# A change to a kernel

A Trainium2 kernel in Tile. Each change is traced through the code before it is run; then its result is given, and at the end why.

## The inputs

From the reference program:

~~~python
D_MODEL = 1024
BATCH = 1
SEQ = 256
DEPTH = 2
GRID_W = 64
CTX_LEN = 256
D_MIX = D_MODEL
BRANCH = D_MIX // 4
HEAD_DIM = 64
BRANCH_HEADS = BRANCH // HEAD_DIM
SSD_HEADS = BRANCH_HEADS
SSD_GROUPS = 2
SSD_STATE = 128
SSD_BC = SSD_GROUPS * SSD_STATE
SSD_CONV = 5
SSD_CONV_CH = BRANCH + 2 * SSD_BC
SSD_CHUNK = 2 * GRID_W
GM_CHUNK = 2 * GRID_W
GM_HEADS = BRANCH_HEADS
GM_HEAD_DIM = BRANCH // GM_HEADS
SC_CONV = 3
CF_CONV = 31
D_FF = 2816
N_EXPERTS = 8
TOP_K = 2
E_FF = 3584
N_DENSE = (DEPTH + 1) // 2
N_MOE = DEPTH // 2
IN_WIDTHS = (SSD_CONV_CH, 2 * SSD_HEADS, BRANCH, 2 * BRANCH, 3 * BRANCH, 2 * BRANCH)
IN_COLS = sum(IN_WIDTHS)
IN_SPLITS = tuple(int(s) for s in np.cumsum(IN_WIDTHS)[:-1])
SSD_CTX_COLS = SSD_CONV_CH + 2 * SSD_HEADS
kernel_name = 'hybrid_ssd_gmlp_conv_moe_dit'
~~~

The reference program's inputs, by name, type and shape:

~~~text
x: float32 [1, 256, 1024]
c: float32 [1, 1024]
ctx: float32 [1, 256, 1024]
c_ctx: float32 [1024]
mod_w: float32 [2, 1024, 6144]
mod_b: float32 [2, 6144]
norm1_g: float32 [2, 1024]
norm2_g: float32 [2, 1024]
w_in: float32 [2, 1024, 2824]
w_out: float32 [2, 1024, 1024]
ssd_conv_w: float32 [2, 5, 768]
ssd_conv_b: float32 [2, 768]
ssd_dt_bias: float32 [2, 2, 4]
ssd_a_log: float32 [2, 2, 4]
ssd_d: float32 [2, 4]
ssd_norm_g: float32 [2, 256]
gm_norm_g: float32 [2, 256]
gm_norm_b: float32 [2, 256]
gm_ws: float32 [2, 4, 128, 128]
gm_bs: float32 [2, 4, 128]
sc_conv_w: float32 [2, 3, 256]
cf_conv_w: float32 [2, 31, 256]
cf_conv_b: float32 [2, 256]
cf_norm_g: float32 [2, 256]
cf_norm_b: float32 [2, 256]
ffn_w1: float32 [1, 1024, 2816]
ffn_w3: float32 [1, 1024, 2816]
ffn_w2: float32 [1, 2816, 1024]
moe_router: float32 [1, 1024, 8]
moe_w1: float32 [1, 8, 1024, 3584]
moe_w3: float32 [1, 8, 1024, 3584]
moe_w2: float32 [1, 8, 3584, 1024]
final_norm_g: float32 [1024]
~~~

## The kernel

This version passes the check below. Parts that the changes do not touch are left out, as marked.

~~~python
from contextlib import ExitStack
import numpy as np
import concourse.bass as bass
import concourse.tile as tile
from concourse import mybir
from concourse.masks import make_identity
F32 = mybir.dt.float32
F32R = mybir.dt.float32r
BF16 = mybir.dt.bfloat16
I32 = mybir.dt.int32
AF = mybir.ActivationFunctionType
ALU = mybir.AluOpType
AX = mybir.AxisListType
PSUM = bass.MemoryType.PSUM
D = 1024
KB = 8
NEG = -1.0e30
DFF_CH = 11
EFF_CH = 7
NE = 8
CAP = 128
_P = {}
# ... lines 23 to 28 left out
NPAR = _n
_XBC, _DT, _Z, _U, _V, _GB, _GC, _XI, _CA, _CG = 0, 768, 776, 1032, 1288, 1544, 1800, 2056, 2312, 2568
WIN_UNITS = {"cf0": (_CA, _CG), "cf1": (_CA + 128, _CG + 128), "xs": (_XBC, _XBC + 128),
             "B": (_XBC + 256, _XBC + 384), "C": (_XBC + 512, _XBC + 640), "u": (_U, _U + 128),
             "z": (_Z, _Z + 128), "sc0": (_GC, _XI), "sc1": (_GB, _GC + 128), "sc2": (_XI + 128, _GB + 128)}
WIN_ORDER = list(WIN_UNITS)
MIX_ORDER = (4, 5, 0, 1, 2, 3, 6, 7)
K_CF, K_GM, K_SC, K_SSD = 6, 4, 0, 2
class Net:
    def __init__(self, tc, d, dump=None):
        self.tc, self.nc, self.d = tc, tc.nc, d
        self.dump = dump or {}
        self.uid = 0
        self.late, self.late1, self.npe = 800, 400, 15
        self.ahead = 5000
        self.sp, self.nt1, self.ndg = (6000, 6000), 6, 3
        self.order = ("vdt xbc cf z sc gm cf_end", "vdt cf xbc z sc gm cf_end")
        self.pins = (False, False)
        self.nraw, self.rpri = 10, 8000
        self.gstep, self.gfrom = 1, 1
        self.g, self.rowp, self.gb4 = {}, 8000, (1, 2)
        self.kact, self.nnorm = [(1, 4, 7)] * 3, 0
        self.mpin = 2
        self.mdve, self.dlate = (1, 1, 1), 0
        self.f1, self.ff = 2, [0] + [3] * 9 + [0]
    def nm(self, s):
        self.uid += 1
        return f"{s}_{self.uid}"
    def dbg(self, key, src):
        if key in self.dump:
            self.nc.sync.dma_start(self.d[self.dump[key]], src)
    def t2(self, shape=(128, 512), dt=F32, tag="t2"):
        return self.T.tile(list(shape), dt, tag=tag, name=self.nm(tag))
    def b4(self, shape=(128, 1024)):
        return self.T.tile(list(shape), F32, tag="b4", name=self.nm("b4"))
    def bank(self, shape=(128, 512), tag="mm"):
        return self.ps.tile(list(shape), F32, tag=tag, name=self.nm(tag))
    def small(self, n, tag):
        return self.S.tile([128, n], F32, tag=tag, name=self.nm(tag))
    def load_raw(self, src, n=2048, tag="raw"):
        if tag == "raw":
            pool, bufs = self.R[self.nload % len(self.R)]
            self.nload += 1
        else:
            pool, bufs = self.W, 1
        raw = pool.tile([128, self.wcols if tag == "raw" else n], F32, tag=tag, name=self.nm(tag), bufs=bufs)
        self.nc.sync.dma_start(raw[:, :n], src)
        return raw
    def split_unit(self, src, n=2048):
        if self.pre:
            return self.pre.pop(0)
        with self.tc.high_priority(offset=self.ahead):
            return self.split(self.load_raw(src, n), n, self.W)
    def split(self, raw, n, pool):
        nc = self.nc
        h, parts, wd = n // 2, [], 1056 if pool is self.W1 else 1024
        for j in range(2):
            s1 = pool.tile([128, wd], F32R, tag="s1", name=self.nm("s1"), bufs=4)
            s2 = pool.tile([128, wd], F32R, tag="s2", name=self.nm("s2"), bufs=4)
            r = raw[:, h * j:h * j + h]
            nc.scalar.copy(s1[:, :h], r)
            nc.vector.tensor_tensor(s2[:, :h], r, s1[:, :h].bitcast(F32), op=ALU.subtract)
            parts.append((s1, s2))
        def cols(a, b):
            s1, s2 = parts[a // h]
            return s1[:, a % h:a % h + b - a], s2[:, a % h:a % h + b - a]
        return cols
    def mm3(self, out, a, b, first, last):
        mm = self.nc.tensor.matmul
        mm(out, a[0], b[0], start=first, stop=False)
        mm(out, a[0], b[1], start=False, stop=False)
        mm(out, a[1], b[0], start=False, stop=last)
    def constants(self, tmp):
        nc, C = self.nc, self.C
        self.ident = C.tile([128, 128], F32, name="ident")
        make_identity(nc, self.ident)
        ones = C.tile([128, 128], F32, name="ones")
        nc.vector.memset(ones, 1.0)
        self.ones = ones
        zer = tmp.tile([128, 128], F32, name="zer")
        nc.vector.memset(zer, 0.0)
        C1 = self.C1
        def tri(name, src, fill, pattern, mult, op, C=C1):
            t = C.tile([128, 128], F32, name=name)
            nc.gpsimd.affine_select(out=t, in_=src, compare_op=op, fill=fill, base=0,
                                    pattern=[[pattern, 128]], channel_multiplier=mult)
            return t
# ... lines 116 to 118 left out
        self.mskf, self.mskb, self.identb = (C1.tile([128, 128], BF16, name=n) for n in ("mskf", "mskb", "identb"))
# ... lines 120 to 122 left out
        self.mhalf = C.tile([128, 4], F32, name="mhalf")
        nc.vector.memset(self.mhalf, -0.5)
    def par(self, l):
        p = self.C1.tile([128, NPAR], F32, tag="par", name=self.nm("par"))
        self.nc.scalar.dma_start(p, self.d["par"][l])
        return {k: p[:, a:b] for k, (a, b) in _P.items()}
    def rsqrt(self, out, var, eps, n, scale=1.0):
        self.nc.vector.tensor_scalar(out, var, scale, eps, op0=ALU.mult, op1=ALU.add)
        self.nc.gpsimd.tensor_tensor(out, out, self.mhalf[:, :n], op=ALU.pow)
    def mod_bank(self, l, b):
# ... lines 133 to 138 left out
        for k in range(8):
            if l == 0 and b == 0 and k < 6:
                if k % 2 == 0:
                    two = (self.XM if k == 4 else self.X).tile([128, 2, 2048], F32, tag=("X1", "X2", "mix")[k // 2],
                                                                name=self.nm("mraw"))
                raw = two[:, k % 2]
                nc.sync.dma_start(raw, self.d["mod_w"][l, b, k])
            else:
                raw = self.load_raw(self.d["mod_w"][l, b, k], tag="raw" if l == 0 and b == 0 and k == 7 else "mraw")
            for g in range(4):
                m = nc.tensor.matmul(ps[32 * g:32 * g + 32, :], self.cs[:, k], raw[:, 512 * g:512 * g + 512],
                                     start=False, stop=(k == 7), tile_position=(0, 32 * g))
                if g == 0 and self.pin:
                    self.tc.keep_in_program_order(m)
            yield
        self.mod_row(b, ps)
        yield
    def mod_bank_dve(self, b):
# ... lines 157 to 159 left out
        for v in vs:
            acc[v] = [self.F.tile([128, 1024], F32, tag=f"ma{j}", name=self.nm("ma"), bufs=1) for j in range(2)] if v == 0 \
                else [self.b4() for j in range(2)]
        for k in range(8):
            raw = self.load_raw(self.d["mod_w"][1, b, k], tag="mraw")
            with self.tc.high_priority(offset=-self.dlate):
                for v in vs:
                    c = self.cs[:, k, v:v + 1]
                    for j in range(2):
                        w = raw[:, 1024 * j:1024 * j + 1024]
                        if k == 0:
                            m = nc.vector.tensor_scalar(acc[v][j], w, c, None, op0=ALU.mult)
                        else:
                            m = nc.vector.scalar_tensor_tensor(acc[v][j], w, c, acc[v][j], op0=ALU.mult, op1=ALU.add)
                        if self.mpin > 1 or (self.mpin == 1 and k == 0):
                            self.tc.keep_in_program_order(m)
            yield
# ... lines 177 to 183 left out
                nc.tensor.matmul(o, self.sel[:, v], acc[v][g // 2][:, 512 * (g % 2):512 * (g % 2) + 512],
                                 start=False, stop=(v == vs[-1]), tile_position=(0, 32 * g))
        self.mod_row(b, ps)
        yield
    def mod_row(self, b, ps):
        nc = self.nc
        row = (self.C if b == 2 else self.C1).tile([128, 512], F32, tag=f"mrow{b}", name=self.nm("mrow"))
        nc.scalar.copy(row, ps)
        gs = ((0, 1, 2, 3), (2, 3), (0, 1))[b]
        pt = self.bank((128, 4, 128), tag="mod")
        for q in range(4):
            nc.tensor.transpose(pt[:, q], row[:, 128 * q:128 * q + 128], self.ident)
        for g in gs:
            i = 2 * b + g // 2
            nc.vector.tensor_copy(self.modc_next[:, i, :, 4 * (g % 2):4 * (g % 2) + 4],
                                  pt[:, :, 32 * g:32 * g + 2].rearrange("p q v -> p v q"))
        self.mrow_next[b] = row
    def gate(self, row, g0, v):
        out = self.b4()
        for j in range(2):
            r = 32 * (g0 + j) + v
            ps = self.bank(tag="mod")
            self.nc.tensor.matmul(ps, self.ident[:, r:r + 1].to_broadcast([128, 128]), row, start=True, stop=True)
            self.nc.scalar.copy(out[:, 512 * j:512 * j + 512], ps)
        return out
    def mod_coef(self, ng, i_sc, tag):
        A = (self.C if tag == "A2" else self.C1).tile([128, 2, 8], F32, tag=tag, name=self.nm(tag))
        self.nc.vector.scalar_tensor_tensor(A, self.modc[:, i_sc], 1.0, ng[:, None, :].to_broadcast([128, 2, 8]),
                                            op0=ALU.add, op1=ALU.mult)
        return A
    def sq(self, ss, t, q, src):
        self.nc.scalar.activation(self.t2()[:, :src.shape[1]], src, AF.Square, accum_out=ss[:, t, q:q + 1])
    def rms(self, ss, t):
        r = self.small(1, "rstd")
        self.nc.vector.tensor_reduce(r, ss[:, t], axis=AX.X, op=ALU.add)
        self.rsqrt(r, r, 1e-6, 1, scale=1.0 / D)
        return r
    def rms_diag(self, ss, t):
        if t == 2:
            self.gt = self.b4() if self.nnorm in self.gb4 else self.t2()
        self.g[t] = self.gt[:, 128 * t:128 * t + 128]
        self.nc.vector.tensor_scalar(self.g[t], self.ident, self.rms(ss, t), None, op0=ALU.mult)
    def norm_mod(self, rows, A, i_sh):
        nc = self.nc
        X1 = self.X.tile([128, 8, 512], F32R, tag="X1", name=self.nm("X1"))
        X2 = self.X.tile([128, 8, 512], F32R, tag="X2", name=self.nm("X2"))
        kact = self.kact[self.nnorm]
        self.nnorm += 1
        for v in (1, 0):
            s = slice(256 * v, 256 * v + 256)
            for k in range(8):
                pt = self.bank((128, 256))
                for j in range(2):
                    nc.tensor.matmul(pt[:, 128 * j:128 * j + 128], rows[2 * v + j][:, 128 * k:128 * k + 128], self.g[2 * v + j],
                                     start=True, stop=True)
                h = self.t2((128, 256), tag="t1")
                sh, sc = self.modc[:, i_sh, v, k:k + 1], A[:, v, k:k + 1]
                nc.scalar.activation(X1[:, k, s], pt, AF.Identity, bias=sh, scale=sc)
# ... lines 242 to 247 left out
    def proj_cm(self, w, blk, X, s):
        ps = self.bank()
        for k in range(8):
            c = 256 * k + 128 * blk
            self.mm3(ps[:, s], w(c, c + 128), (X[0][:, k, s], X[1][:, k, s]), k == 0, k == 7)
        return ps
    def proj_tm(self, w, n, X, t):
        ps = self.bank()
        ts = slice(128 * t, 128 * t + 128)
        for k in range(8):
            self.mm3(ps[:, :n], (X[0][:, k, ts], X[1][:, k, ts]), w(n * k, n * k + n), k == 0, k == 7)
        return ps
    def win_unit(self, l, name):
        return self.split_unit(self.d["w_in"][l, WIN_ORDER.index(name)])
    def seqs(self, ap, n):
        return ap.rearrange("p (s t) -> p s t", t=256)[:, :n]
    def conv(self, acc, src, w, bias, n, centre=True, skip=()):
# ... lines 265 to 277 left out
    def centre(self, acc, src, w, bias, n):
        c = w.shape[1] // 2
        if bias is None:
            self.nc.scalar.activation(self.seqs(acc, n), self.seqs(src, n), AF.Copy, scale=w[:, c:c + 1])
        else:
            self.nc.scalar.activation(self.seqs(acc, n), self.seqs(src, n), AF.Identity, scale=w[:, c:c + 1], bias=bias)
    def layer_norm(self, out, src, n):
        nc = self.nc
        mv = self.small(8, "mv").rearrange("p (t c) -> p t c", c=2)
        for j in range(n):
            st = self.small(6, "bn")
            nc.vector.bn_stats(st, src[j])
            nc.vector.bn_aggr(mv[:, j], st)
        r = self.small(4, "rstd4")
        self.rsqrt(r[:, :n], mv[:, :n, 1], 1e-5, n)
        for j in range(n):
            nc.vector.tensor_scalar(out[j], src[j], mv[:, j, 0:1], r[:, j:j + 1], op0=ALU.subtract, op1=ALU.mult)
    def mixer(self, l, X, p, fill):
        nc = self.nc
        full = l == 0
        nt = 4 if full else 2
        ns = nt // 2
        NT = 128 * nt
        sx = slice(0, NT)
        mix = self.XM.tile([128, 8, 512], F32, tag="mix", name=self.nm("mix"))
        st = dict(l=l, X=X, p=p, mix=mix, nt=nt, ns=ns, sx=sx, fill=fill)
        for part in self.order[l].split():
            getattr(self, "mx_" + part)(st)
        return mix
    def mx_vdt(self, st):
        nc, p, nt = self.nc, st["p"], st["nt"]
        w = self.split_unit(self.d["w_vdt"][st["l"]], 2112)
        v = st["v"] = self.b4((128, 4, 256))
        dtr = self.small(32, "dtr").rearrange("p (t c) -> p t c", c=8)
        for t in (2, 3, 0, 1):
# ... lines 313 to 317 left out
        with self.tc.high_priority(offset=self.sp[st["l"]]):
            self.ssd_dt(dtr, p)
            if st["ns"] == 1:
                st["E"] = {(t, r): self.ssd_decay(t, r, self.M.tile([128, 4, 128], F32, tag="E", name=self.nm("E")))
                           for t in range(nt) for r in range(2)}
        st["fill"](self.f1 if st["l"] else 2)
    def mx_xbc(self, st):
        nc, p, ns, l = self.nc, st["p"], st["ns"], st["l"]
        bc = st["bc"] = self.M.tile([128, 2, 512], F32, tag="bc", name=self.nm("bc"))
        cc = st["cc"] = self.M.tile([128, 2, 256 * ns], F32, tag="cc", name=self.nm("cc"))
        xbc = [self.t2(), self.t2()] + [bc[:, j] for j in range(2)] + [cc[:, j] for j in range(2)]
        for i, name in enumerate(("xs", "B", "C")):
            w = self.win_unit(l, name)
            n2 = 2 if name != "C" else ns
            for j in range(2):
                b = 2 * i + j
                s = slice(0, 256 * n2)
                ps = self.proj_cm(w, j, st["X"], s)
                raw, acc = self.t2(), self.t2()
                cw, cb = p["xw"][:, 5 * b:5 * b + 5], p["xb"][:, b:b + 1]
                nc.scalar.copy(raw[:, s], ps[:, s])
                self.centre(acc, ps, cw, cb, n2)
                self.conv(acc, raw, cw, cb, n2, centre=False)
                nc.scalar.activation(xbc[b][:, s], acc[:, s], AF.Silu)
            st["fill"](self.f1 if st["l"] else 2)
        with self.tc.high_priority(offset=self.sp[l]):
            self.ssd_states(xbc, p, ns)
    def mx_cf(self, st):
        nc, p, ns, sx, l = self.nc, st["p"], st["ns"], st["sx"], st["l"]
        NT = 256 * ns
        st["cv"] = cvs = []
        for j in range(2):
# ... lines 350 to 352 left out
            sg, ga = self.t2(), self.M.tile([128, NT], F32, tag="ga", name=self.nm("ga"))
            nc.scalar.activation(sg[:, sx], cg[:, sx], AF.Sigmoid)
            nc.vector.tensor_tensor(ga, ca[:, sx], sg[:, sx], op=ALU.mult)
            cv = self.M.tile([128, NT], F32, tag="cv", name=self.nm("cv"))
            cw, cb = p["cfw"][:, 31 * j:31 * j + 31], p["cfb"][:, j:j + 1]
            pe = [] if l == 0 else [t for t in range(31) if t != 15][:self.npe]
            if pe:
                ps = self.bank((128, 256), tag="sm")
                for i, t in enumerate([15] + pe):
                    o = t - 15
                    lo, hi = max(0, -o), 256 - max(0, o)
                    dg = self.M.tile([128, 128], F32, tag="dg", name=self.nm("dg"))
                    nc.scalar.activation(dg, self.ident, AF.Copy, scale=cw[:, t:t + 1])
                    nc.tensor.matmul(ps[:, lo:hi], dg, ga[:, lo + o:hi + o], start=(i == 0), stop=(i == len(pe)))
                nc.scalar.activation(cv, ps, AF.Identity, bias=cb)
                with self.tc.high_priority(offset=-self.late1):
# ... lines 369 to 374 left out
    def mx_z(self, st):
        nc, nt = self.nc, st["nt"]
        w = self.win_unit(st["l"], "z")
        zs = st["zs"] = self.b4((128, 4, 256))
        for t in range(nt):
            ps = self.proj_tm(w, 256, st["X"], t)
            nc.scalar.activation(zs[:, t], ps[:, :256], AF.Silu)
        st["fill"](self.f1 if st["l"] else 2)
        with self.tc.high_priority(offset=self.sp[st["l"]]):
            self.ssd_y(st)
    def mx_sc(self, st):
        nc, p, ns, sx, mix = self.nc, st["p"], st["ns"], st["sx"], st["mix"]
        gcs, accs = [None] * 2, [None] * 2
        if ns == 1:
            own = self.b4((128, 4, 256))
        tile = lambda i: own[:, i] if ns == 1 else self.t2()
        plan = {"sc0": (("gc", 0), ("xi", 0)), "sc1": (("gb", 0), ("gc", 1)), "sc2": (("xi", 1), ("gb", 1))}
        for name, blocks in plan.items():
# ... lines 393 to 405 left out
    def mx_gm(self, st):
        nc, p, nt, sx, mix, v = self.nc, st["p"], st["nt"], st["sx"], st["mix"], st["v"]
        w = self.win_unit(st["l"], "u")
        u = self.b4((128, 2, 512))
        for t in range(nt):
            nc.scalar.activation(v[:, t], v[:, t], AF.Gelu_apprx_tanh)
# ... lines 412 to 418 left out
        for j in range(2):
            ps = self.bank((128, 4, 128))
            for t in range(nt):
                for hh in range(2):
                    h = 2 * j + hh
                    nc.tensor.matmul(ps[64 * hh:64 * hh + 64, t], v[:, t, 64 * h:64 * h + 64],
                                     p["ws"][:, 128 * h:128 * h + 128], start=True, stop=True,
                                     tile_position=(0, 64 * hh))
            sb = self.t2((128, 4, 128))
            nc.vector.tensor_tensor(sb[:, :nt], ps[:, :nt],
                                    p["bs"][:, 128 * j:128 * j + 128][:, None, :].to_broadcast([128, nt, 128]),
# ... lines 430 to 432 left out
    def mx_cf_end(self, st):
        nc, p, nt, sx = self.nc, st["p"], st["nt"], st["sx"]
        cn = []
        for t in range(nt):
            pt = self.bank()
            for j in range(2):
                nc.tensor.transpose(pt[:, 128 * j:128 * j + 128], st["cv"][j][:, 128 * t:128 * t + 128], self.ident)
            c = self.t2((128, 256), tag="t1")
            nc.scalar.copy(c, pt[:, :256])
            cn.append(c)
# ... lines 443 to 449 left out
    def ssd_dt(self, dtr, p):
        nc = self.nc
        S = lambda tag: self.small(32, tag).rearrange("p (t c) -> p t c", c=8)
        e, z, q, s, dt = S("d_e"), S("d_z"), S("d_q"), S("d_s"), S("d_dt")
        V = nc.vector
# ... lines 455 to 483 left out
    def ssd_states(self, xbc, p, ns):
# ... lines 485 to 487 left out
        for t in order:
            pt = self.bank((128, 4, 128), tag="sm")
            for b in range(4):
                nc.tensor.transpose(pt[:, b], xbc[b][:, 128 * t:128 * t + 128], self.ident)
            xs = self.t2((128, 4, 64), tag="t1")
            tokb = tb[t] = self.t2((128, 2, 128), tag="t1")
            nc.scalar.copy(xs.rearrange("p h c -> p (h c)"), pt[:, 0:2].rearrange("p b c -> p (b c)"))
            nc.scalar.copy(tokb, pt[:, 2:4])
            if t < 2 * ns:
                xdt = self.M.tile([128, 2, 4, 64], F32, tag="xdt", name=self.nm("xdt"))
            else:
                xdt = self.t2((128, 2, 4, 64))
            dt = self.dt[:, t].rearrange("p (r h) -> p r h", r=2)
            de = self.de[:, t].rearrange("p (r h) -> p r h", r=2)
            nc.vector.tensor_tensor(xdt, xs[:, None].to_broadcast([128, 2, 4, 64]),
                                    dt[:, :, :, None].to_broadcast([128, 2, 4, 64]), op=ALU.mult)
            xdd = xd[t] = self.t2((128, 2, 4, 64))
            nc.vector.tensor_tensor(xdd, xdt, de[:, :, :, None].to_broadcast([128, 2, 4, 64]), op=ALU.mult)
            if t < 2 * ns:
                self.dx[t] = self.M.tile([128, 4, 64], F32, tag="dx", name=self.nm("dx"))
                nc.vector.tensor_tensor(self.dx[t], xs, p["sd"][:, :, None].to_broadcast([128, 4, 64]), op=ALU.mult)
            self.xdt[t] = xdt
        for t in order:
# ... lines 511 to 513 left out
            s = st[t] = self.M.tile([128, 2, 4, 64], F32, tag="st", name=self.nm("st"))
            for r in range(2):
                nc.scalar.copy(s[:, r].rearrange("p (g h) c -> p g h c", g=2), ps[:, :, r])
        def step(ent, t, r):
            for h in range(4):
                nc.vector.scalar_tensor_tensor(st[t][:, r, h], ent[:, h], self.cd[:, t, 4 * r + h:4 * r + h + 1],
                                               st[t][:, r, h], op0=ALU.mult, op1=ALU.add)
            return st[t][:, r]
# ... lines 522 to 530 left out
    def ssd_decay(self, t, r, E):
        nc = self.nc
        pf = self.bank((128, 4, 128), tag="sm")
        for h in range(4):
            c = 4 * r + h
            nc.tensor.matmul(pf[:, h], self.dta[:, t, c:c + 1].to_broadcast([128, 128]),
                             self.U if r == 0 else self.L, start=True, stop=False)
            nc.tensor.matmul(pf[:, h], self.identb, self.mskf if r == 0 else self.mskb, start=False, stop=True)
        for h in range(4):
            c = 4 * r + h
            nc.scalar.activation(E[:, h], pf[:, h], AF.Exp, bias=self.nf[:, t, c:c + 1])
        return E
    def ssd_y(self, st):
# ... lines 544 to 547 left out
        def inner(t):
# ... lines 549 to 553 left out
            for r in range(2):
                E = st["E"][t, r] if "E" in st else self.ssd_decay(t, r, self.t2((128, 4, 128)))
# ... lines 556 to 559 left out
            for h in range(4):
                for r in range(2):
                    nc.tensor.matmul(py[:, h], Ms[r][:, h], self.xdt[t][:, r, h], start=(r == 0), stop=(r == 1))
            y = self.t2((128, 4, 64), tag="t1")
            nc.vector.tensor_tensor(y, self.dx[t], py, op=ALU.add)
            ys.append(y)
        def outer(t):
            ts = slice(128 * t, 128 * t + 128)
            y = ys[t]
            rs = [r for r in range(2) if self.ent[t, r] is not None]
            po = self.bank((128, 2, 4, 64), tag="sm")
            for r in rs:
                for g in range(2):
                    nc.tensor.matmul(po[:, r, 2 * g:2 * g + 2], cc[:, g, ts], self.ent[t, r][:, 2 * g:2 * g + 2],
                                     start=True, stop=True)
            off = self.t2((128, 2, 4, 64))
            r0, nr = rs[0], len(rs)
            ef = self.ef[:, t].rearrange("p (r h) -> p r h", r=2)
            nc.vector.tensor_tensor(off[:, r0:r0 + nr], po[:, r0:r0 + nr],
# ... lines 579 to 582 left out
            nc.vector.tensor_tensor(yf, yf, zs[:, t], op=ALU.mult)
            junk = self.t2((128, 256), tag="t1")
            nc.scalar.activation(junk, yf, AF.Square, accum_out=ss[:, t:t + 1])
        if ns == 1:
# ... lines 587 to 602 left out
    def out_proj(self, l, mix, gates, tts, ss, begin=None, done=None):
        nc = self.nc
        n = len(tts)
        s = slice(0, 128 * n)
        X1 = self.X.tile([128, 8, 512], F32R, tag="X1", name=self.nm("X1"))
        if n == 4:
            X2 = self.X.tile([128, 8, 512], F32R, tag="X2", name=self.nm("X2"))
# ... lines 610 to 616 left out
        for cb in range(4):
            w = self.split_unit(self.d["w_out"][l, cb])
            c = slice(256 * cb, 256 * cb + 256)
            for t in tts:
                ps = self.proj_tm(w, 256, (X1, X2), t)
                with self.tc.high_priority(offset=self.rowp if cb == 3 else 0):
                    self.add_gated(t, c, ps[:, :256], gates[t // 2])
                    self.sq(ss, t, cb, self.res[t][:, c])
                    if cb == 3 and not done:
                        self.rms_diag(ss, t)
                if done:
                    done(cb, t)
    def add_gated(self, t, c, src, gate):
        nc = self.nc
        tmp = self.t2((128, 512), tag="t2")[:, :c.stop - c.start]
        nc.vector.tensor_tensor(tmp, src, gate[:, c], op=ALU.mult)
        nc.vector.tensor_tensor(self.res[t][:, c], self.res[t][:, c], tmp, op=ALU.add)
    def ffn(self, X, acc, gates, ss, fill):
# ... lines 635 to 661 left out
        for c in range(DFF_CH):
            if c == DFF_CH - 1:
                second(c - 1, prev)
            G1 = self.F.tile([128, 2, 512], F32R, tag="G1", name=self.nm("G1"))
            G2 = self.F.tile([128, 2, 512], F32R, tag="G2", name=self.nm("G2"))
            w1 = self.split_unit(self.d["f_w1"][c])
            w3 = self.split_unit(self.d["f_w3"][c])
            for b in range(2):
                s = self.t2()
                for hs in (slice(256, 512), slice(0, 256)) if c == 0 else (sx,):
                    p1 = self.proj_cm(w1, b, X, hs)
                    nc.scalar.activation(s[:, hs], p1[:, hs], AF.Silu)
                    p3 = self.proj_cm(w3, b, X, hs)
                    nc.vector.tensor_tensor(s[:, hs], s[:, hs], p3[:, hs], op=ALU.mult)
                nc.scalar.copy(G1[:, b], s)
                nc.vector.tensor_tensor(G2[:, b], s, G1[:, b].bitcast(F32), op=ALU.subtract)
            if prev is not None and c < DFF_CH - 1:
                second(c - 1, prev)
            prev = (G1, G2)
            fill(self.ff[c])
        second(DFF_CH - 1, prev)
    def route(self):
        nc, E = self.nc, self.E
        V = nc.vector
        T = lambda nm, *sh: E.tile([128, 2, 8, *sh], F32, name=nm)
        lg, sel, oh1, oh2 = self.lg, T("sel"), T("oh1"), T("oh2")
        tie = T("tie")
        big = E.tile([128, 3, 2, 8, 8], F32, tag="Y1", name="big", bufs=1)
        low, gt, ge = (big[:, i] for i in range(3))
        nc.gpsimd.iota(tie, pattern=[[0, 2], [-1, 8]], base=8, channel_multiplier=0, allow_small_or_imprecise_dtypes=True)
        nc.gpsimd.iota(low, pattern=[[0, 2], [1, 8], [-1, 8]], base=0, channel_multiplier=0,
                       allow_small_or_imprecise_dtypes=True)
        V.tensor_scalar(low, low, 0.0, None, op0=ALU.is_gt)
        rank = T("rank")
        mine = lg[:, :, :, None].to_broadcast([128, 2, 8, 8])
        for t in range(2):
            mine = lg[:, t, :, None].to_broadcast([128, 8, 8])
            other = lg[:, t, None, :].to_broadcast([128, 8, 8])
            V.tensor_tensor(gt[:, t], other, mine, op=ALU.is_gt)
            V.tensor_tensor(ge[:, t], other, mine, op=ALU.is_equal)
        V.tensor_tensor(ge, ge, low, op=ALU.mult)
        V.tensor_tensor(gt, gt, ge, op=ALU.add)
        V.tensor_reduce(rank, gt, axis=AX.X, op=ALU.add)
        V.tensor_scalar(sel, rank, 1.5, None, op0=ALU.is_lt)
        m = E.tile([128, 4, 2], F32, name="mx")
        pr = E.tile([128, 2, 2], F32, name="pr")
        comb, tmp = T("comb"), T("tmp")
        bc = lambda a: a[:, :, None].to_broadcast([128, 2, 8])
        def weights():
            V.tensor_scalar(oh1, rank, 0.5, None, op0=ALU.is_lt)
# ... lines 712 to 732 left out
        pos = E.tile([128, 3, 8], F32, name="pos")
        V.tensor_copy(pos, pp)
        iot = E.tile([128, 128], F32, name="iot")
        nc.gpsimd.iota(iot, pattern=[[1, 128]], base=0, channel_multiplier=0, allow_small_or_imprecise_dtypes=True)
        self.comb, self.sel, self.pos, self.iot, self.tie, self.tmp = comb, sel, pos, iot, tie, tmp
        cnt = E.tile([128, 1], F32, name="cnt")
        V.tensor_reduce(cnt, pos[:, 2], axis=AX.X, op=ALU.max)
        cnti = E.tile([128, 1], I32, name="cnti")
# ... lines 741 to 743 left out
    def one_hot(self, P, pos, sel):
        for t in range(2):
            self.nc.vector.tensor_scalar(P[:, t], self.iot, pos[:, t], sel[:, t], op0=ALU.is_equal, op1=ALU.mult)
    def gather(self, Ps, XEs, PTs):
        nc = self.nc
        n = len(XEs)
        for k in range(8):
            pg = self.bank((128, n, 128), tag="sm")
            for s, H in enumerate(self.H):
                for t in range(2):
                    nc.tensor.matmul(pg, H[:, t, 128 * k:128 * k + 128], Ps[:, t], start=(s == t == 0), stop=(s == t == 1))
            A, sh = self.mA[:, k:k + 1], self.msh[:, k:k + 1]
            h = self.t2((128, n, 128))
            nc.vector.tensor_scalar(h, pg, A, sh, op0=ALU.mult, op1=ALU.add)
            for i in range(n):
                x = XEs[i][:, 0, k]
                nc.scalar.activation(x, pg[:, i], AF.Identity, bias=sh, scale=A)
                nc.vector.tensor_tensor(XEs[i][:, 1, k], h[:, i], x.bitcast(F32), op=ALU.subtract)
            yield
        for i in range(n):
            pt = self.bank((128, 2, 128), tag="sm")
            for t in range(2):
                nc.tensor.transpose(pt[:, t], Ps[:, t, i].bitcast(F32), self.ident)
            nc.scalar.copy(PTs[i], pt)
    def xe_tile(self):
        return self.E.tile([128, 2, 8, 128], F32R, tag="XE", name=self.nm("XE"), bufs=3)
    def pt_tile(self):
        return self.E.tile([128, 2, 128], F32R, tag="PT", name=self.nm("PT"), bufs=3)
    def moe_first(self, src, XE, c, aside=lambda: None):
        nc = self.nc
        hs = []
        for name in ("m_w1", "m_w3"):
            ps = self.bank(tag="mm")
            for kh in range(2):
                w = self.split_unit(src(name, c, kh))
                for kk in range(4):
                    k = 4 * kh + kk
                    self.mm3(ps, (XE[:, 0, k], XE[:, 1, k]), w(512 * kk, 512 * kk + 512), k == 0, k == 7)
                aside()
            hs.append(ps)
        g = self.t2()
        nc.scalar.activation(g, hs[0], AF.Silu)
        nc.vector.tensor_tensor(g, g, hs[1], op=ALU.mult)
        return g
    def moe_second(self, src, c, g, y):
        nc, E = self.nc, self.E
        pt = self.bank((128, 4, 128), tag="sm")
        for j in range(4):
            nc.tensor.transpose(pt[:, j], g[:, 128 * j:128 * j + 128], self.ident)
        G1 = E.tile([128, 4, 128], F32R, tag="G1", name=self.nm("G1"), bufs=2)
        G2 = E.tile([128, 4, 128], F32R, tag="G2", name=self.nm("G2"), bufs=2)
        nc.scalar.copy(G1, pt)
        nc.vector.tensor_tensor(G2, pt, G1.bitcast(F32), op=ALU.subtract)
        for hb in range(2):
            w = self.split_unit(src("m_w2", c, hb))
            for b in range(2):
                j = 2 * hb + b
                for hf in range(2):
                    o = 1024 * b + 512 * hf
                    self.mm3(y[hf], (G1[:, j], G2[:, j]), w(o, o + 512), c == 0 and j == 0, c == EFF_CH - 1 and j == 3)
    def scatter(self, PT, y, cmb):
        nc, E = self.nc, self.E
        Y1 = E.tile([128, 1024], F32R, tag="Y1", name=self.nm("Y1"), bufs=1)
        Y2 = E.tile([128, 1024], F32R, tag="Y2", name=self.nm("Y2"), bufs=1)
        for hf in range(2):
            s = slice(512 * hf, 512 * hf + 512)
            yg = self.t2()
            nc.vector.tensor_tensor(yg, y[hf], self.g2[:, s], op=ALU.mult)
            nc.scalar.copy(Y1[:, s], yg)
            nc.vector.tensor_tensor(Y2[:, s], yg, Y1[:, s].bitcast(F32), op=ALU.subtract)
        yield
        for t in range(2):
            for hf in range(2):
                s = slice(512 * hf, 512 * hf + 512)
                ps = self.bank(tag="mm")
                nc.tensor.matmul(ps, PT[:, t], Y1[:, s], start=True, stop=False)
                nc.tensor.matmul(ps, PT[:, t], Y2[:, s], start=False, stop=True)
                a = self.res[t][:, s]
                nc.vector.scalar_tensor_tensor(a, ps, cmb[:, t], a, op0=ALU.mult, op1=ALU.add)
    def ys(self):
        return [self.bank(tag=f"y{hf}") for hf in range(2)]
    def moe(self):
        nc, E = self.nc, self.E
        XE, PT = {}, {}
        def gather(e0):
            P = E.tile([128, 2, 2, 128], F32R, tag="P", name=self.nm("P"), bufs=1)
            for i in range(2):
                e = e0 + i
                self.one_hot(P[:, :, i], self.pos[:, :, e:e + 1], self.sel[:, :, e:e + 1])
                XE[e], PT[e] = self.xe_tile(), self.pt_tile()
            yield from self.gather(P, [XE[e0], XE[e0 + 1]], [PT[e0], PT[e0 + 1]])
        def run(gen, n=1000):
            for _ in range(n):
                if next(gen, self) is self:
                    break
        pend, side, late = None, iter(()), iter(())
        run(gather(0))
        self.weights()
        for e in range(NE):
            src = lambda name, c, i, e=e: self.d[name][e, c, i]
            for c in range(EFF_CH):
                if e == 0 and c == 2:
                    self.g2 = self.gate(self.mrow[2], 2, 0)
                    self.fg = self.b4()
                    nc.scalar.dma_start(self.fg, self.d["fng"])
                g = self.moe_first(src, XE[e], c, lambda: run(side, self.gstep))
                run(late)
                if pend is not None:
                    late = self.moe_finish(*pend, PT)
                    run(late, 1)
                if c == 0:
                    y = self.ys()
                pend = (e, src, c, g, y)
                if c == self.gfrom and e % 2 == 1 and e + 1 < NE:
                    side = gather(e + 1)
        run(self.moe_finish(*pend, PT))
    def moe_finish(self, e, src, c, g, y, PT):
        self.moe_second(src, c, g, y)
        if c == EFF_CH - 1:
            yield from self.scatter(PT[e], y, self.comb[:, :, e:e + 1])
    def moe_rest(self):
        nc, E, V = self.nc, self.E, self.nc.vector
        cur = E.tile([128, 1], F32, name="cur")
        V.memset(cur, 8.0)
        self.final()
        with self.tc.If(self.most > CAP):
            with self.tc.For_i(0, NE, 1) as e:
                oh = E.tile([128, 2, 8], F32, tag="r_oh", name="r_oh")
                V.tensor_scalar(oh, self.tie, cur, None, op0=ALU.is_equal)
                got = []
                for name, a in (("pos", self.pos[:, :2]), ("sel", self.sel), ("comb", self.comb)):
                    q = self.tmp
                    r = E.tile([128, 2, 1], F32, tag="r_" + name, name="r_" + name)
# ... lines 877 to 881 left out
                P = E.tile([128, 2, 1, 128], F32R, tag="P", name="r_P", bufs=1)
                self.one_hot(P[:, :, 0], pos, sel)
                XE, PT = self.xe_tile(), self.pt_tile()
                for _ in self.gather(P, [XE], [PT]):
                    pass
                src = lambda name, c, i: self.d[name][bass.ds(e, 1), c, i].rearrange("a p c -> (a p) c")
                y = self.ys()
                for c in range(EFF_CH):
                    g = self.moe_first(src, XE, c)
                    self.moe_second(src, c, g, y)
                for _ in self.scatter(PT, y, cmb):
# ... lines 893 to 895 left out
    def run(self):
        tc, nc, d = self.tc, self.nc, self.d
        with ExitStack() as ex:
            pool = lambda name, bufs=1, **kw: ex.enter_context(tc.tile_pool(name=name, bufs=bufs, **kw))
            self.C = pool("const")
            self.S = pool("small", 2)
            self.rt = self.C.tile([128, 8, 8], F32, name="rt")
            with ExitStack() as er:
                with ExitStack() as e1:
                    self.C1 = e1.enter_context(tc.tile_pool(name="const1", bufs=1))
                    self.cs = self.C1.tile([128, 8, 32], F32, name="cs")
                    self.modb = self.C1.tile([32, 512], F32, name="modb")
                    with tc.tile_pool(name="ctmp", bufs=1, reuse_waits="tile") as tmp:
                        cs_raw = tmp.tile([128, 8, 32], F32, name="cs_raw")
                        nc.sync.dma_start(cs_raw, d["cc"])
                        nc.sync.dma_start(self.modb, d["mod_b"])
                        nc.sync.dma_start(self.rt, d["router"])
                        nc.scalar.activation(self.cs, cs_raw, AF.Silu)
                        self.constants(tmp)
                    self.phase1(e1, er)
                with ExitStack() as e2:
                    self.phase2(e2)
    def mods(self, l):
        self.modc_next = self.C.tile([128, 6, 2, 8], F32, tag="modc", name=self.nm("modc"), bufs=2)
        self.mrow_next = {}
        for b in range(3):
            yield from self.mod_bank_dve(b) if l and self.mdve[b] else self.mod_bank(l, b)
    def phase1(self, ex, er):
        tc, nc, d = self.tc, self.nc, self.d
        pool = lambda name, bufs=1, **kw: ex.enter_context(tc.tile_pool(name=name, bufs=bufs, reuse_waits="tile", **kw))
        ps = pool("psum", 1, space=PSUM)
        n_ps = {"mm": 4, "sm": 3, "mod": 1}
        self.bank = lambda shape=(128, 512), tag="mm": ps.tile(list(shape), F32, tag=tag, name=self.nm(tag),
                                                               bufs=n_ps[tag])
        self.W = self.W1 = pool("weights")
        self.R, self.nload = [(self.W, 2)], 0
        self.wcols, self.pre = 2112, []
        self.T = _Bufs(pool("tmp"), {"t2": 8, "b4": 4, "t1": self.nt1})
        self.X = pool("X")
        xm = ExitStack()
        self.XM = xm.enter_context(tc.tile_pool(name="XM", bufs=1, reuse_waits="tile"))
        gen = [None]
        def fill(n):
            for _ in range(n):
                if gen[0] is not None:
                    try:
                        next(gen[0])
                    except StopIteration:
                        gen[0] = None
        x4 = [self.b4() for _ in range(4)]
        src = [(d["x"] if t < 2 else d["ctx"])[128 * (t % 2):128 * (t % 2) + 128] for t in range(4)]
        ss = self.small(8, "ss2").rearrange("p (t c) -> p t c", c=2)
        for t in (2, 3, 0, 1):
            nc.sync.dma_start(x4[t], src[t])
            for q in range(2):
                self.sq(ss, t, q, x4[t][:, 512 * q:512 * q + 512])
# ... lines 952 to 955 left out
        for l in range(2):
            full = l == 0
            self.pin = self.pins[l]
            p = self.par(l)
            self.modc, self.mrow = self.modc_next, self.mrow_next
            A1 = self.mod_coef(p["n1g"], 1, "A1")
            if not full:
                x4 = self.res
            X = self.norm_mod(x4, A1, 0)
# ... lines 965 to 969 left out
            with tc.tile_pool(name=f"mix{l}", bufs=1, reuse_waits="tile") as mp:
                self.M = _Bufs(mp, {"cv": 2, "ga": 2, "xdt": 4 if full else 2, "dx": 4 if full else 2, "st": 4, "dg": self.ndg, "E": 4})
                mix = self.mixer(l, X, p, fill)
                self.dbg(f"mix{l}", mix if full else mix[:, :, :256])
            fill(100)
            if full:
                rx = er.enter_context(tc.tile_pool(name="resx", bufs=1, side="right", reuse_waits="tile"))
                er2 = ExitStack()
                rc = er2.enter_context(tc.tile_pool(name="resc", bufs=1, side="right", reuse_waits="tile"))
                self.res = [(rx if t < 2 else rc).tile([128, 1024], F32, name=f"res{t}") for t in range(4)]
                for t in range(4):
                    nc.sync.dma_start(self.res[t], src[t])
            A2 = self.mod_coef(p["n2g"], 4, "A2")
            gates = [self.gate(self.mrow[1], 0, v) for v in range(2 if full else 1)]
            ss = self.small(16, "ss4").rearrange("p (t c) -> p t c", c=4)
            if full:
# ... lines 986 to 990 left out
            if full:
                X = self.norm_mod(self.res, A2, 3)
                ss = self.small(8, "ss2").rearrange("p (t c) -> p t c", c=2)
                with tc.tile_pool(name="ffn", bufs=2, reuse_waits="tile") as self.F:
                    acc = self.XM.tile([128, 4, 1024], F32, tag="mix", name="facc")
                    mrow2 = self.mrow[2]
                    gates = [self.gate(mrow2, 2, v) for v in range(2)]
                    self.sel = self.F.tile([128, 2, 32], F32, name="sel", bufs=1)
                    nc.vector.memset(self.sel, 0.0)
# ... lines 1000 to 1005 left out
    def last_proj(self, l, mix, gates, A2, ss, xm, er):
        tc, nc, C = self.tc, self.nc, self.C
        RA, shR = C.tile([128, 8, 8], F32, name="RA"), C.tile([128, 8], F32, name="shR")
        self.lg = C.tile([128, 2, 8], F32, name="lg")
# ... lines 1010 to 1016 left out
        def begin():
            xm.close()
            pool = lambda name: er.enter_context(tc.tile_pool(name=name, bufs=1, side="right", reuse_waits="tile"))
            hp, self.W2 = pool("H"), pool("weights2")
            self.H = [hp.tile([128, 2, 1024], F32R, name=f"H{i}") for i in range(2)]
        def done(cb, t):
            pt = self.bank((128, 2, 128), tag=("sm", "mod")[t])
            for j in range(2):
                c = 256 * cb + 128 * j
                nc.tensor.transpose(pt[:, j], self.res[t][:, c:c + 128], self.ident)
            xT = self.t2((128, 2, 128), tag="t1")
            nc.scalar.copy(xT, pt)
            for j in range(2):
                k = 2 * cb + j
                nc.tensor.matmul(lgp[t], xT[:, j], RA[:, k], start=(k == 0), stop=(k == 7))
            if cb == 0 and t == 1:
                two = self.X.tile([128, 2, 2048], F32, tag="X2", name="first")
                self.first = []
                for kh in range(2):
                    nc.sync.dma_start(two[:, kh], self.d["m_w1"][0, 0, kh])
                    self.first.append(self.split(two[:, kh], 2048, self.W2))
        self.out_proj(l, mix, gates, [0, 1], ss, begin, done)
        H1, H2 = self.H
        with tc.high_priority(offset=self.rpri):
            for t in range(2):
                r = self.rms(ss, t)
                nc.vector.scalar_tensor_tensor(self.lg[:, t], lgp[t], r, shR, op0=ALU.mult, op1=ALU.add)
                for j in range(2):
                    s, h = slice(512 * j, 512 * j + 512), self.t2()
                    nc.scalar.activation(H1[:, t, s], self.res[t][:, s], AF.Copy, scale=r)
                    nc.vector.tensor_scalar(h, self.res[t][:, s], r, None, op0=ALU.mult)
                    nc.vector.tensor_tensor(H2[:, t, s], h, H1[:, t, s].bitcast(F32), op=ALU.subtract)
        self.mA, self.msh = A2[:, 0], sh
    def phase2(self, ex):
        tc, nc, d = self.tc, self.nc, self.d
        pool = lambda name, bufs=1, **kw: ex.enter_context(tc.tile_pool(name=name, bufs=bufs, reuse_waits="tile", **kw))
        ps = pool("psum2", 1, space=PSUM)
        n_ps = {"mm": 4, "sm": 2, "y0": 1, "y1": 1}
        self.bank = lambda shape=(128, 512), tag="mm": ps.tile(list(shape), F32, tag=tag if tag != "mod" else "mm",
                                                               name=self.nm(tag), bufs=n_ps.get(tag, 4))
        self.R, self.nload = [(pool(f"raw{i}"), 1) for i in range(self.nraw)], 0
        self.E = pool("moe")
        self.W = self.W2
        self.wcols, self.pre = 2048, self.first
        self.T = _Bufs(self.E, {"t2": 4, "b4": 2})
        with tc.high_priority(offset=self.rpri):
            self.route()
        self.moe()
        self.moe_rest()
    def final(self):
        nc = self.nc
        ss = self.small(8, "ss2").rearrange("p (t c) -> p t c", c=2)
        for t in range(2):
            for hf in range(2):
                self.sq(ss, t, hf, self.res[t][:, 512 * hf:512 * hf + 512])
            r = self.rms(ss, t)
            out = self.E.tile([128, 1024], F32, tag=f"Y{t + 1}", name=self.nm("out"), bufs=1)
            for hf in range(2):
                s = slice(512 * hf, 512 * hf + 512)
                o = out[:, s]
                nc.vector.scalar_tensor_tensor(o, self.res[t][:, s], r, self.fg[:, s], op0=ALU.mult, op1=ALU.mult)
                nc.sync.dma_start(self.d["out"][128 * t:128 * t + 128, s], o)
class _Bufs:
    def __init__(self, pool, bufs):
        self.pool, self.bufs = pool, bufs
    def tile(self, shape, dt, tag, name):
        return self.pool.tile(shape, dt, tag=tag, name=name, bufs=self.bufs.get(tag, 1))
def layout(inputs):
    f = {k: np.asarray(v) for k, v in inputs.items()}
    dt = f["x"].dtype
    cont = np.ascontiguousarray
    a = {"x": cont(f["x"][0]), "ctx": cont(f["ctx"][0])}
    cc = np.zeros((128, 8, 32), dt)
    cc[:, :, 0] = f["c"][0].reshape(8, 128).T
# ... lines 1091 to 1096 left out
    def km(w):
        return w.reshape(w.shape[0], 8, 128, w.shape[2]).transpose(0, 2, 1, 3)
# ... lines 1099 to 1114 left out
    def cols(w, n):
        return w.reshape(2, n, 128).transpose(0, 2, 1)
    def taps(w, n):
        return w.reshape(2, w.shape[1], n, 128).transpose(0, 3, 2, 1).reshape(2, 128, -1)
    def rep(w):
        w = w.reshape(2, 1, -1)
        return np.broadcast_to(w, (2, 128, w.shape[2]))
# ... lines 1122 to 1130 left out
def kernel(**inputs):
# ... lines 1132 to 1136 left out
    for k, v in arrays.items():
        d[k[3:-5]] = nc.dram_tensor(k, v.shape, mybir.dt.from_np(v.dtype), kind="ExternalInput").ap()
    d["out"] = nc.dram_tensor("out_0_dram", (256, 1024), F32, kind="ExternalOutput").ap()
# ... lines 1140 to 1144 left out
~~~

## The check

Each version is built for the chip and then run in the instruction-level simulator with its race detector on. The run must end, and the outputs must be finite and agree with the reference within bounds. A version can fail by a data race, a semaphore race, a deadlock, NaN or inf, wrong values, a read of memory that it has not written, or a refusal by the build. The simulator fills memory that was never written with NaN and refuses most reads of bytes that still belong to an earlier tile. Tile gives a tile its slot at its first write; tiles of one tag take their slots in the order in which the code first writes them, while other ready work may be reordered; a deadlock over slots is found when the kernel is built. The race detector takes semaphore waits and drains, with what follows from them, as order. Queue order serves between TensorE's matmuls and transposes, except in the row-tile case below; on another engine it does not order a compute instruction's write after an earlier compute instruction's read, whatever the distance. It also counts as data races, when nothing orders them, two engines on one PSUM bank and 32-partition quadrant, reads included; two matmuls from different row tiles of one tiling mode into one bank and quadrant; and two Pool instructions in which different Q7 cores both read or both write the same 16 partitions, the cores being counted from each operand's start partition. A wait on an engine's compute instruction covers its earlier compute instructions. Most reads of SBUF or PSUM bytes last written under another tensor's name are refused, padding included.

## Change 1, to the kernel above

~~~diff
--- before.py
+++ after.py
@@ -45,7 +45,7 @@
         self.order = ("vdt xbc cf z sc gm cf_end", "vdt cf xbc z sc gm cf_end")
         self.pins = (False, False)
         self.nraw, self.rpri = 10, 8000
-        self.gstep, self.gfrom = 1, 1
+        self.gstep, self.gfrom, self.nonce = 1, 1, 3
         self.g, self.rowp, self.gb4 = {}, 8000, (1, 2)
         self.kact, self.nnorm = [(1, 4, 7)] * 3, 0
         self.mpin = 2
@@ -67,6 +67,10 @@
         return self.S.tile([128, n], F32, tag=tag, name=self.nm(tag))
     def load_raw(self, src, n=2048, tag="raw"):
         if tag == "raw":
+            if self.nload == len(self.R) and self.once:
+                raw = self.once.pop(0)
+                self.nc.sync.dma_start(raw, src)
+                return raw
             pool, bufs = self.R[self.nload % len(self.R)]
             self.nload += 1
         else:
@@ -198,8 +202,8 @@
             nc.vector.tensor_copy(self.modc_next[:, i, :, 4 * (g % 2):4 * (g % 2) + 4],
                                   pt[:, :, 32 * g:32 * g + 2].rearrange("p q v -> p v q"))
         self.mrow_next[b] = row
-    def gate(self, row, g0, v):
-        out = self.b4()
+    def gate(self, row, g0, v, out=None):
+        out = self.b4() if out is None else out
         for j in range(2):
             r = 32 * (g0 + j) + v
             ps = self.bank(tag="mod")
@@ -686,7 +690,7 @@
         T = lambda nm, *sh: E.tile([128, 2, 8, *sh], F32, name=nm)
         lg, sel, oh1, oh2 = self.lg, T("sel"), T("oh1"), T("oh2")
         tie = T("tie")
-        big = E.tile([128, 3, 2, 8, 8], F32, tag="Y1", name="big", bufs=1)
+        big = E.tile([128, 3, 2, 8, 8], F32, tag="P", name="big", bufs=1)
         low, gt, ge = (big[:, i] for i in range(3))
         nc.gpsimd.iota(tie, pattern=[[0, 2], [-1, 8]], base=8, channel_multiplier=0, allow_small_or_imprecise_dtypes=True)
         nc.gpsimd.iota(low, pattern=[[0, 2], [1, 8], [-1, 8]], base=0, channel_multiplier=0,
@@ -766,7 +770,7 @@
                 nc.tensor.transpose(pt[:, t], Ps[:, t, i].bitcast(F32), self.ident)
             nc.scalar.copy(PTs[i], pt)
     def xe_tile(self):
-        return self.E.tile([128, 2, 8, 128], F32R, tag="XE", name=self.nm("XE"), bufs=3)
+        return self.XP.tile([128, 2, 8, 128], F32R, tag="XE", name=self.nm("XE"), bufs=3)
     def pt_tile(self):
         return self.E.tile([128, 2, 128], F32R, tag="PT", name=self.nm("PT"), bufs=3)
     def moe_first(self, src, XE, c, aside=lambda: None):
@@ -803,8 +807,8 @@
                     self.mm3(y[hf], (G1[:, j], G2[:, j]), w(o, o + 512), c == 0 and j == 0, c == EFF_CH - 1 and j == 3)
     def scatter(self, PT, y, cmb):
         nc, E = self.nc, self.E
-        Y1 = E.tile([128, 1024], F32R, tag="Y1", name=self.nm("Y1"), bufs=1)
-        Y2 = E.tile([128, 1024], F32R, tag="Y2", name=self.nm("Y2"), bufs=1)
+        Y = self.O.tile([128, 2, 1024], F32R, tag="Y", name=self.nm("Y"))
+        Y1, Y2 = Y[:, 0], Y[:, 1]
         for hf in range(2):
             s = slice(512 * hf, 512 * hf + 512)
             yg = self.t2()
@@ -843,8 +847,8 @@
             src = lambda name, c, i, e=e: self.d[name][e, c, i]
             for c in range(EFF_CH):
                 if e == 0 and c == 2:
-                    self.g2 = self.gate(self.mrow[2], 2, 0)
-                    self.fg = self.b4()
+                    gf = self.O.tile([128, 2, 1024], F32, tag="gf", name="gf")
+                    self.g2, self.fg = self.gate(self.mrow[2], 2, 0, gf[:, 0]), gf[:, 1]
                     nc.scalar.dma_start(self.fg, self.d["fng"])
                 g = self.moe_first(src, XE[e], c, lambda: run(side, self.gstep))
                 run(late)
@@ -929,7 +933,7 @@
                                                                bufs=n_ps[tag])
         self.W = self.W1 = pool("weights")
         self.R, self.nload = [(self.W, 2)], 0
-        self.wcols, self.pre = 2112, []
+        self.wcols, self.pre, self.once = 2112, [], []
         self.T = _Bufs(pool("tmp"), {"t2": 8, "b4": 4, "t1": self.nt1})
         self.X = pool("X")
         xm = ExitStack()
@@ -1055,10 +1059,12 @@
         self.bank = lambda shape=(128, 512), tag="mm": ps.tile(list(shape), F32, tag=tag if tag != "mod" else "mm",
                                                                name=self.nm(tag), bufs=n_ps.get(tag, 4))
         self.R, self.nload = [(pool(f"raw{i}"), 1) for i in range(self.nraw)], 0
-        self.E = pool("moe")
+        self.E, self.XP, self.O = pool("moe"), pool("xe"), pool("out")
+        once = lambda p, tag, bufs: p.tile([128, 2048], F32, tag=tag, name=self.nm("once"), bufs=bufs)
+        self.once = [once(*a) for a in ((self.O, "gf", 1), (self.O, "Y", 1), (self.XP, "XE", 3))][:self.nonce]
         self.W = self.W2
         self.wcols, self.pre = 2048, self.first
-        self.T = _Bufs(self.E, {"t2": 4, "b4": 2})
+        self.T = _Bufs(self.E, {"t2": 4})
         with tc.high_priority(offset=self.rpri):
             self.route()
         self.moe()
@@ -1066,11 +1072,12 @@
     def final(self):
         nc = self.nc
         ss = self.small(8, "ss2").rearrange("p (t c) -> p t c", c=2)
+        both = self.O.tile([128, 2, 1024], F32, tag="Y", name=self.nm("out"))
         for t in range(2):
             for hf in range(2):
                 self.sq(ss, t, hf, self.res[t][:, 512 * hf:512 * hf + 512])
             r = self.rms(ss, t)
-            out = self.E.tile([128, 1024], F32, tag=f"Y{t + 1}", name=self.nm("out"), bufs=1)
+            out = both[:, t]
             for hf in range(2):
                 s = slice(512 * hf, 512 * hf + 512)
                 o = out[:, s]
~~~

### Trace

1. The diff, hunk by hunk.
- `__init__`: adds `self.nonce = 3`.
- `load_raw`: when `self.nload == len(self.R)` and `self.once` is not empty, the DMA goes into a popped `once` tile and `nload` is not advanced.
- `gate`: optional `out` in place of a `b4` tile.
- `route`: `big` moves from tag `Y1` to tag `P` in pool `moe`, bufs 1.
- `xe_tile`: tag `XE`, bufs 3, moves to new pool `xe`.
- `scatter`: `Y1`, `Y2` become halves of one F32R tile, tag `Y`, new pool `out`.
- `moe`: `g2` and `fg` become halves of tile `gf`, tag `gf`, pool `out`.
- `phase1`: `self.once = []`.
- `phase2`: creates pools `xe` and `out`, three `once` tiles of [128, 2048] F32 on tags `gf`, `Y`, `XE`; drops `b4` from `self.T`.
- `final`: both output rows share one tile `both`, tag `Y`.

2. Phase 1 under the new branch. `self.R` has length 1, so `nload == 1` holds on the second raw load, but `self.once` is `[]` and the code falls through to the old path. It is set on the `wcols` line, directly after `self.R`, before any load. Phase 1 emits the same instructions as before.

3. Space per partition. Old: `b4` 2 × 4096, `Y1` 4096, `Y2` 4096, `XE` 3 × 8192, total 40960 bytes. New: `gf` 8192, `Y` 8192, `XE` 3 × 8192, total 40960. Each `once` tile is 2048 × 4 = 8192 bytes, the size of its tag. `big` is 3·2·8·8·4 = 1536 bytes and `P` is 2·2·128·4 = 2048, so tag `P` does not grow. The sum is unchanged; only the placement over three pools differs.

4. Counting the loads of phase 2. `nraw` is 10 and `self.pre = self.first` holds two units. `moe_first` calls `split_unit` four times, `moe_second` twice, and `moe_second` of chunk c is emitted after `moe_first` of chunk c+1.
- c=0: two from `pre`, then loads 1, 2 (`nload` 2).
- c=1: loads 3 to 6, then second(0): loads 7, 8 (`nload` 8).
- c=2: `gate` and the `fng` DMA come first; then m_w1 takes loads 9, 10 (`nload` 10); m_w3 kh=0 takes `once[0]` (tag `gf`), kh=1 takes `once[1]` (tag `Y`); second(1) hb=0 takes `once[2]` (tag `XE`), hb=1 goes to `R[10 % 10]`, `nload` 11.
After that the list is empty, so `moe_rest` sees the old path. All sources have n = 2048, which matches the whole-tile DMA `dma_start(raw, src)`.

5. Tag `Y`, one slot. First writes in code order: `once[1]` at e=0, c=2; `Y` of scatter for e=0 (emitted at e=1, c=0) up to e=7; `both`; then the tiles inside the `If`. `once[1]` is read only by the four instructions of its `split` and is then free. Each `Y` is read by its own scatter matmuls, emitted by `run(late)` one chunk later, long before the next scatter. Every tile ends before its successor begins.

6. Tag `XE`, three slots. `gather(0)` writes XE[0], XE[1]; `once[2]` takes the third slot at e=0, c=2 and is released after its split. The next gather starts at `c == gfrom and e % 2 == 1`, that is e=1, c=1: XE[2] and XE[3] need two slots, which are the slot of `once[2]` and that of XE[0], last read at e=0, c=6. Both releases precede those writes in the code, so this tag has room.

7. Tag `P` with `big`. `big` is written by `iota` and read last, in the printed lines, by `V.tensor_reduce(rank, gt, ...)`; `P` is first written by `one_hot`, which needs `pos` and `sel`, both after `rank`. The body of `weights` is partly left out; its printed line reads `rank`, not `big`. No cycle appears here.

8. Tag `gf`, one slot (`bufs=1` for the `once` tile, pool default 1 for `gf`). Which tile gets the slot first? `once[0]` is created first, in `phase2`, but a slot is given at the first write and tiles of a tag are first written in code order. The lines at e=0, c=2 run:
`self.g2, self.fg = self.gate(self.mrow[2], 2, 0, gf[:, 0]), gf[:, 1]`
`nc.scalar.dma_start(self.fg, self.d["fng"])`
`g = self.moe_first(src, XE[e], c, ...)`
By step 4, `once[0]` is written by load 11, inside that `moe_first`, after the writes to `gf`. Is the count short by three, so that the `once` loads fall before c=2? `route` and `gather` print no load; `gather` uses only `H`, `P` and PSUM; eight loads precede c=2, and eleven would be needed. So `gf` takes the slot first.

9. Following it through. `gf` is released after its last reader: `self.g2[:, s]` in every `scatter` and `self.fg[:, s]` in `final`. The DMA into `once[0]` must wait for that release. That DMA carries `m_w3` chunk 2, kh=0 of expert 0. Its split feeds `mm3` into `hs[1]`, which gives `g`, which feeds `moe_second(…, c=2, …)` accumulating into `y`, which `scatter` reads in `tensor_tensor(yg, y[hf], self.g2[:, s], ...)`. That reader of `gf` depends on the data of `once[0]`, and `once[0]` waits for the slot `gf` holds. The cycle is in the data flow and slot order, so reordering of other ready work cannot break it. The raised priority `offset=self.ahead` on the load does not change the first-write order within a tag.

10. Remaining places. `gate` writes `gf[:, 0][:, 512*j:512*j+512]` from PSUM on ScalarE, a legal copy into SBUF, and the DMA fills `gf[:, 1]`; both halves are written before being read. `scatter` writes all of `Y[:, 0]` and `Y[:, 1]` over hf = 0, 1 before its matmuls. `final` writes `both[:, t][:, s]` and stores the same slice. With `b4` gone from `self.T`, a stray call would get bufs 1; none is printed in phase 2, and parts of `route`, `weights` and `moe_rest` are left out.

11. Weighing. Space is level, and tags `Y`, `XE` and `P` close on their release order. Tag `gf` has one slot, taken by the long-lived `gf` one call before the load that needs it, and the readers of `gf` depend on that load. This holds on every schedule that keeps first writes in code order, and a deadlock over slots is found at build, before any race or value could show. A placement refusal from the extra pools is possible but has no support in the byte count. The forecast is a deadlock found when the kernel is built.

Verdict before the run: it deadlocks (chance of passing: 10 in 100).

### Result

The version deadlocked.

~~~text
DeadlockException: Deadlock detected!
Tile raw_1362_7873 (needed by I-7874, InstDMACopy from kernel.py::79) is waiting for a slot of tag 'raw' of pool 'raw0' (bufs=1); all of that tag's slots are held by raw_1304_7637.
Tile raw_1371_7907 (needed by I-7908, InstDMACopy from kernel.py::79) is waiting for a slot of tag 'raw' of pool 'raw1' (bufs=1); all of that tag's slots are held by raw_1310_7660.
Tile raw_1376_7929 (needed by I-7930, InstDMACopy from kernel.py::79) is waiting for a slot of tag 'raw' of pool 'raw2' (bufs=1); all of that tag's slots are held by raw_1315_7682.
Tile raw_1382_7952 (needed by I-7953, InstDMACopy from kernel.py::79) is waiting for a slot of tag 'raw' of pool 'raw3' (bufs=1); all of that tag's slots are held by raw_1321_7705.
Tile raw_1387_7974 (needed by I-7975, InstDMACopy from kernel.py::79) is waiting for a slot of tag 'raw' of pool 'raw4' (bufs=1); all of that tag's slots are held by raw_1326_7727.
Tile raw_1393_7997 (needed by I-7998, InstDMACopy from kernel.py::79) is waiting for a slot of tag 'raw' of pool 'raw5' (bufs=1); all of that tag's slots are held by raw_1335_7761.
Tile raw_1398_8019 (needed by I-8020, InstDMACopy from kernel.py::79) is waiting for a slot of tag 'raw' of pool 'raw6' (bufs=1); all of that tag's slots are held by raw_1340_7783.
Tile once_1196_7116 (needed by I-7562, InstDMACopy from kernel.py::72) is waiting for a slot of tag 'gf' of pool 'out' (bufs=1); all of that tag's slots are held by gf_7508.
Tile raw_1407_8053 (needed by I-8054, InstDMACopy from kernel.py::79) is waiting for a slot of tag 'raw' of pool 'raw7' (bufs=1); all of that tag's slots are held by raw_1346_7806.
Tile P_2085_10788 (needed by I-10789, InstTensorScalarPtr from kernel.py::750) is waiting for a slot of tag 'P' of pool 'moe' (bufs=1); all of that tag's slots are held by P_1540_8585.
If the tiles on a line above must be live at the same time, raise bufs= for their tag or give some of them another tag.
[cut]
~~~

## Trying a fix

Steps 8 and 9 found it: `once_1196_7116`, needed by the DMA I-7562, waits for the slot of tag `gf` held by `gf_7508`. The message is cut. The repair must write `once[0]` first; moving the `gate` block one chunk later does so.

~~~diff
--- before.py
+++ after.py
@@ -847,5 +847,5 @@
             src = lambda name, c, i, e=e: self.d[name][e, c, i]
             for c in range(EFF_CH):
-                if e == 0 and c == 2:
+                if e == 0 and c == 3:
                     gf = self.O.tile([128, 2, 1024], F32, tag="gf", name="gf")
                     self.g2, self.fg = self.gate(self.mrow[2], 2, 0, gf[:, 0]), gf[:, 1]
~~~

At c=3 all three `once` loads precede the block in the code, so `once[0]` takes tag `gf` first and leaves after its split. The first reader of `g2`, `scatter` for e=0, is emitted at e=1, so no use comes early. `gate` still takes two of four `mm` banks, and space is unchanged. The remaining risk is a fault hidden by the deadlock in left-out lines or in the new pools; it weighs little. Chance of passing: 88 in 100.

The patched version passed the check.

The run confirms that with the `gate` block at c=3 the build no longer deadlocks and the outputs agree with the reference; the patched version was not run on a chip. The patch cures the fault for the check. All three `once` loads stay, and only the earlier issue of `gate` and the `fng` DMA is given up. Emitting the block just after `moe_first` at c=2 would also put the first writes in the needed order, untested. That the repair "must write `once[0]` first" is too strict: a second slot for tag `gf`, or another tag for `once[0]`, would also break this cycle if the space allows it; neither was tried.

## Why change 1 failed

By the check's rule, Tile gives a slot at the first write, and tiles of one tag are first written in code order. With one slot, the later tile waits for every reader of the earlier one, so no such reader may depend on the later tile's data. Before the change `g2` and `fg` had the two `b4` slots to themselves in the printed lines, and no raw load used that tag.

On a chip. The build stops while the instructions are being ordered, so no program exists and nothing reaches a chip.

The trace in hindsight. Steps 8 and 9 decided it: the first-write order on the single slot, and the cycle through `scatter`. Three wordings are loose without changing a conclusion: the matmuls of `scatter` for e=7 (step 5) are emitted by the last `run(self.moe_finish(*pend, PT))` together with its writes, not one chunk later; at e=1, c=1 (step 6) the code only makes the generator, whose first writes are emitted from c=2, and `gather` (step 8) also uses `mA`, `msh`, `ident`, a `t2` tile and the `XE` and `PT` tiles, with no raw load. The load count of step 4 rested on `route` and `weights`, partly left out, holding no raw load; the message bears out the resulting order on the tag. Steps 7 and 10 also leaned on left-out lines. The patched version keeps pools `xe` and `out`, the tags `Y`, `XE`, `P` and the missing `b4` entry, which settles for the check the placement doubt of step 11 and the stray `b4` doubt of step 10. The trace named no second fault, and the run showed none.

To carry over. When a short-lived tile borrows the tag of a long-lived tile and the tag has one slot, find which of the two has its first write earlier in code order. No use of the earlier tile may depend on the data of the later one. If the long-lived tile's readers depend on the borrowed data, the borrowed tile's first write must come first, or it needs another slot or another tag.
